# Hybrid pooling and attention layer with adaptive modulation and layer normalisation

A Trainium2 kernel in raw Bass, and a series of changes to it. Each change is traced through the code, then its result is given.

The kernel computes matrix products in three passes over a high and a low part of each operand: the scalar engine makes the high parts, the vector engine the low parts, and the tensor engine accumulates into the eight banks of `ps`. In its first phase, loop index `k` prepares row tile `k` while products run for `kt = k - LAG`. Two modulation columns are summed in `ps[:, 5]`, partly by `direct` and partly from `acc` in `mod_columns`; transposes of `x` go to bank 4 in `turn_first` and then to bank 5 in `turn_rest`, and the vector engine turns both banks into `u32`. Semaphores such as `u_made`, `mod_made`, `mod_done` and `x_turned` order the engines. Later phases run the gated projections, pooling, attention, output product and normalisation.

## The inputs

The reference program's inputs, by name, type and shape:

~~~text
x: float32 [1, 1024, 2048]
c: float32 [1, 2048]
w_ada: float32 [1, 2048, 6144]
b_ada: float32 [1, 6144]
w_in: float32 [1, 2048, 8704]
w_pool_grp: float32 [1, 4, 256, 256]
pool_scale: float32 [1, 1024]
sinks: float32 [1, 16]
w_pool_up: float32 [1, 1024, 2048]
w_attn_up: float32 [1, 1024, 2048]
w_out: float32 [1, 2048, 2048]
ln_g: float32 [1, 2048]
ln_b: float32 [1, 2048]
~~~

## The kernel

This version passes the check below. Parts that the changes do not touch are left out, as marked.

~~~python
from contextlib import ExitStack
import concourse.bass as bass
from concourse import mybir
F32 = mybir.dt.float32
F32R = mybir.dt.float32r
ALU = mybir.AluOpType
ACT = mybir.ActivationFunctionType
AX = mybir.AxisListType
P = 128
D = 2048
S = 1024
NK = D // P
POOL_WINDOWS = (2, 4, 8, 16)
PAD = 16
PW = 1024
AW = 1024
KVW = 256
HD = 64
BLK = 128
NB = S // BLK
QG = 4
OFF_PGATE = PW
OFF_Q = 2 * PW
OFF_K = OFF_Q + AW
OFF_V = OFF_K + KVW
OFF_AGATE = OFF_V + KVW
OFF_MERGE = OFF_AGATE + AW
ALPHA = 2.0 ** 0.25
EPS = 1e-5
MASKED = -1e30
GC = 256
HS = S // 2
NPAIR = 8
RING = 4
G_V, G_PIN, G_SILU, G_Q, G_MERGE, G_UP, G_OUT = 1, 2, 6, 14, 18, 34, 42
READ_UP = 4 * G_MERGE
OC = 512
NOUT = 8
DIRECT = 5
REST_AT = 1
LAG = 2
PASSES = ((0, 0), (0, 1), (1, 0))
def first_pair(g):
    return NPAIR * g + NPAIR
def first_out(og):
    return first_pair(G_OUT) + NK * og
def hybrid_layer(nc, x, c, w_ada, b_ada, w_in, w_pool_grp, pool_scale, sinks,
                 w_pool_up, w_attn_up, w_out, ln_g, ln_b, out):
    with ExitStack() as ctx:
        def sb(name, shape, dt=F32):
            return ctx.enter_context(nc.sbuf_tensor(name, shape, dt))
        def sem(name):
            return ctx.enter_context(nc.semaphore(name))
        def scratch(name, shape):
            return nc.dram_tensor(name, shape, F32, kind="Internal").ap()
        d_k = scratch("d_k", (KVW, S))
        d_v = scratch("d_v", (S, KVW))
        d_p = scratch("d_p", (PW, S))
        d_silu = scratch("d_silu", (PW + AW, S))
        d_q = scratch("d_q", (AW, S))
        d_tanh = scratch("d_tanh", (2 * D, S))
        d_y = scratch("d_y", (PW + AW, S))
        d_m = scratch("d_m", (D, S))
        d_gate = scratch("d_gate", (NK, P))
        with nc.sbuf_tensor("act_raw", [P, 2, NK, S], F32) as act_raw:
            pass
        act = sb("act", [P, 2, NK, S], F32R)
        wraw = sb("wraw", [P, RING, 2, GC])
        wsp = sb("wsp", [P, RING, 2, 2, GC], F32R)
        ident = sb("ident", [P, P])
        ones = sb("ones", [P, 1])
        mask = sb("mask", [P, 2 * BLK])
        csb = sb("csb", [P, 16])
        ctanh = sb("ctanh", [P, 16])
        bias_mod = sb("bias_mod", [P, NK, 2])
        bias_gate = sb("bias_gate", [P, NK])
        mod = sb("mod", [P, NK, 2])
        gcol = sb("gcol", [P, NK])
        pscale = sb("pscale", [P, 8])
        sink = sb("sink", [P, 16])
        corr = sb("corr", [P, 4, 16])
        small = sb("small", [P, 8, 4])
        stats = sb("stats", [P, 4, 4, 6])
        mv = sb("mv", [P, 4, 2])
        lnc = sb("lnc", [P, 8, 4])
        W1 = sb("W1", [P, 8256])
        with nc.sbuf_tensor("R2", [P, 5120], F32) as R2:
            pass
        with nc.sbuf_tensor("pooled", [P, 2, 2, S], F32R) as pooled, \
                nc.sbuf_tensor("wg", [P, 2, 2, 256], F32R) as wg:
            pass
        with nc.sbuf_tensor("qs", [P, 2, QG * BLK], F32R) as qs, \
                nc.sbuf_tensor("ks", [P, 2, 2 * BLK], F32R) as ks, \
                nc.sbuf_tensor("vz", [P, 2, 2, 2, P], F32R) as vz, \
                nc.sbuf_tensor("pt", [P, 2, 2, QG * BLK], F32R) as pt:
# ... lines 96 to 107 left out
        PB = PAD + S
# ... lines 109 to 127 left out
        ps = ctx.enter_context(nc.psum_tensor("ps", [P, 8, 512], F32))
# ... lines 129 to 135 left out
        c_tanh = sem("c_tanh")
        w_landed = [sem(f"w_landed{n}") for n in range(RING)]
        w_hi = sem("w_hi")
        w_lo = sem("w_lo")
        w_used = sem("w_used")
        x_landed = [sem(f"x_landed{n}") for n in range(2)]
        ada_landed = [[sem(f"ada_landed{n}_{s}") for s in range(2)] for n in range(4)]
        x_turned = sem("x_turned")
# ... lines 144 to 146 left out
        mod_made = sem("mod_made")
        u_made = sem("u_made")
        a_hi = sem("a_hi")
        a_lo = sem("a_lo")
# ... lines 151 to 213 left out
        tail_stored = sem("tail_stored")
        def wait(eng, s, value):
            if not isinstance(value, int) or value > 0:
                eng.wait_ge(s, value)
        ada_v = w_ada[0].rearrange("(t p) n -> p t n", p=P)
# ... lines 219 to 221 left out
        IN, PUP, AUP, OUT = range(4)
        ada_slot = [k % 4 if k < 12 else k % 2 for k in range(NK)]
        def ada_uses(k):
            return sum(ada_slot[m] == ada_slot[k] for m in range(k + 1))
        def ada_before(k):
            return max((m for m in range(k) if ada_slot[m] == ada_slot[k]), default=None)
        block = ctx.enter_context(nc.Block())
        @block.sync
        def _(sp):
            def load(q, slot, dst, src):
                wait(sp, w_lo, q - RING + 1)
                sp.dma_start(dst, src).then_inc(w_landed[slot], 16)
            def load_pair(g, j, which, col, k0):
                load(first_pair(g) + j, j % RING, wraw[:, j % RING], w_v[which][:, k0:k0 + 2, bass.ds(col, GC)])
            sp.dma_start(rows[0:16, 0, :], c[0].rearrange("(t p) -> t p", p=P)).then_inc(setup_in, 16)
            sp.dma_start(rows[0:48, 1, :], b_ada[0].rearrange("(t p) -> t p", p=P)).then_inc(setup_in, 16)
            sp.dma_start(rows[0:8, 2, :], pool_scale[0].rearrange("(t p) -> t p", p=P)).then_inc(setup_in, 16)
            sp.dma_start(sink[:], sinks[0].partition_broadcast(P)).then_inc(setup_in, 16)
            def load_ada(k):
                before = ada_before(k)
                for s, off in ((0, D), (1, 0)):
                    if before is not None:
                        sp.wait_ge(mod_done, 2 * before + s + 1)
                    sp.dma_start(ada_slots[ada_slot[k]][:, s], ada_v[:, :, off + k * P:off + (k + 1) * P]).then_inc(
                        ada_landed[ada_slot[k]][s], 16)
            load_ada(0)
            for k in range(NK):
                wait(sp, x_turned, k - 1)
                sp.dma_start(xb[:, k % 2], x_v[:, :, k * P:(k + 1) * P]).then_inc(x_landed[k % 2], 16)
                if k + 1 < NK:
                    load_ada(k + 1)
                if k % 2 == 0:
                    for n, off in ((k, OFF_K), (k + 1, OFF_V)):
                        load(n, n % RING, wraw[:, n % RING], w_v[IN][:, k:k + 2, off:off + GC])
            for j in range(NPAIR):
                load_pair(G_V, j, IN, OFF_V, 2 * j)
# ... lines 258 to 276 left out
            with sp.Fori(0, 8) as i:
                for j in range(NPAIR):
                    load_pair(i + G_UP, j, PUP if j < 4 else AUP, i * GC, 2 * (j % 4))
            def load_out(og, k, c):
                load(first_out(og) + k, k % RING, wraw[:, k % RING].rearrange("p k n -> p (k n)"),
                     w_out[0][k * P:(k + 1) * P, bass.ds(c * OC, OC)])
            with sp.Fori(0, 4) as i:
                for k in range(NK):
                    load_out(i, k, i)
            for chunk in range(3):
                for k in range(NK):
                    load_out(4 + chunk, k, chunk)
                    m = (chunk - 1) * NK + k - 3
                    if 0 <= m < NK:
                        wait(sp, late_lo, m - 1)
                        sp.dma_start(lateraw[:, m % 2], w_out[0][m * P:(m + 1) * P, 3 * OC:]).then_inc(
                            late_landed[m % 2], 16)
# ... lines 294 to 297 left out
        def _(pool):
            def start(dst, src):
                pool.sem_inc(pool_steps, 1)
                return pool.dma_start(dst, src)
# ... lines 302 to 312 left out
            def store_banks(dst, row, ready, count, src=stage):
                for b in range(4):
                    t, h = b // 2, b % 2
                    pool.wait_ge(ready, count + b + 1)
                    start(dst[bass.ds(row + t * P, P), h * HS:(h + 1) * HS], src[:, b]).then_inc(stored[b], 16)
# ... lines 318 to 347 left out
            def load_qkv(n, p, it):
                wait(pool, qkv_lo, it)
                first = isinstance(n, int) and n == 0
                for par in range(2):
                    src = d_q[(2 * p + par) * QG * HD:(2 * p + par + 1) * QG * HD, bass.ds(n * BLK, BLK)]
                    start(qraw[par * HD:(par + 1) * HD], src.rearrange("(g d) n -> d g n", d=HD)
                                   ).then_inc(q_landed, 16)
                if first:
                    start(kraw[:, BLK:], d_k[p * P:(p + 1) * P, 0:BLK]).then_inc(q_landed, 16)
                    start(vraw[:, 1], d_v[0:BLK, p * P:(p + 1) * P]).then_inc(q_landed, 16)
                else:
                    start(kraw, d_k[p * P:(p + 1) * P, bass.ds((n - 1) * BLK, 2 * BLK)]
                                   ).then_inc(q_landed, 16)
                    start(vraw, d_v[bass.ds((n - 1) * BLK, 2 * BLK), p * P:(p + 1) * P]
                                   .rearrange("(h k) n -> k h n", h=2)).then_inc(q_landed, 16)
            def load_asilu(n, p, it):
                wait(pool, yatt_made, it)
                for par in range(2):
                    r = PW + (2 * p + par) * QG * HD
                    start(asilu[par * HD:(par + 1) * HD],
                                   d_silu[r:r + QG * HD, bass.ds(n * BLK, BLK)].rearrange("(g d) n -> d g n", d=HD)
                                   ).then_inc(asilu_landed, 16)
            def store_yatt(n, p, it):
                pool.wait_ge(yatt_made, it + 1)
                for par in range(2):
                    r = PW + (2 * p + par) * QG * HD
                    start(d_y[r:r + QG * HD, bass.ds(n * BLK, BLK)].rearrange("(g d) n -> d g n", d=HD),
                                   yst[par * HD:(par + 1) * HD]).then_inc(yatt_stored, 16)
# ... lines 376 to 380 left out
            for b in range(4):
                pool.wait_ge(stored[b], 16 * G_MERGE)
            def merge_group(n, p, it, after):
                if after is not None:
                    load_qkv(*after)
                store_yatt(n, p, it)
                if after is not None:
                    load_asilu(*after)
                store_banks(d_tanh, it * GC, act_read, it * 4)
            merge_group(0, 0, 0, (0, 1, 1))
# ... lines 391 to 395 left out
            def load_fill(f, src, raw):
                wait(pool, a_lo, f - 1)
                start(raw[:, f % 2], src[(f % NK) * P:(f % NK + 1) * P, :]).then_inc(fill_landed[f % 2], 16)
            pool.wait_ge(ypool_stored, 16 * 16)
# ... lines 400 to 427 left out
            def store_out(cc):
                pool.wait_ge(zb_made, (cc + 1) * 4)
                cols = slice(cc * OC, (cc + 1) * OC)
                start(out_v[:, 0:4, cols], z[:, :, cols]).then_inc(out_stored[cc], 16)
                pool.wait_ge(out_stored[cc], 16)
                start(z[:, :, cols], x_v[:, 4:8, cols]).then_inc(x_in_z[cc], 16)
# ... lines 434 to 443 left out
            for cc in range(4):
                wait(pool, zb_made, (cc - 1) * 4)
                for s, src in ((0, ln_g), (1, ln_b)):
                    start(lngb[:, cc % 2, s], src[0, cc * OC:(cc + 1) * OC].partition_broadcast(P)
# ... lines 448 to 451 left out
            start(g_all, ln_g[0].partition_broadcast(P)).then_inc(gb_all_landed, 16)
            pool.wait_ge(w_lo, first_out(NOUT - 1))
            start(b_all, ln_b[0].partition_broadcast(P)).then_inc(gb_all_landed, 16)
            for t in range(4):
                parts = 4 if t == 3 else 2
                for n in range(parts):
                    w = D // parts
                    pool.wait_ge(zb_made, 16 + 4 * t + (n + 1) * 4 // parts)
                    start(out_v[:, 4 + t, n * w:(n + 1) * w], z[:, t, n * w:(n + 1) * w]).then_inc(tail_stored, 16)
        @block.tensor
        def _(pe):
            def product(dst, stat, mov, first, last, done=None, start=None, between=None):
                for n, (a, b) in enumerate(PASSES):
                    mm = nc.tensor.matmul(dst, stat(a), mov(b), start=first and n == 0, stop=last and n == 2)
                    if n == 0 and start is not None:
                        mm.then_inc(start, 1)
                    if n == 2 and done is not None:
                        mm.then_inc(done, 1)
                    if between is not None:
                        between()
            def begin_pair(g, j):
                pe.wait_ge(w_lo, first_pair(g) + (j + 1))
            def group_rows(g, reuse, nk=NK, j0=0, kt0=0, bank0=0, hooks=None, fill0=None):
                for k in range(nk):
                    j = j0 + k // 2
                    if k % 2 == 0:
                        begin_pair(g, j)
                    if hooks and k in hooks:
                        hooks[k]()
                    if fill0 is not None:
                        pe.wait_ge(a_lo, fill0 + kt0 + k + 1)
                    for b in range(4):
                        t, h = b // 2, b % 2
                        if k == 0:
                            reuse(b)
                        product(ps[:, bank0 + b, :],
                                lambda a: wsp[:, j % RING, a, k % 2, t * P:(t + 1) * P],
                                lambda a: act[:, a, kt0 + k, h * HS:(h + 1) * HS],
                                k == 0, k == nk - 1,
                                done=gemm_done if k == nk - 1 else None,
                                start=w_used if k % 2 == 0 and b == 0 else None)
            pe.wait_ge(consts, 5)
            pe.wait_ge(setup_in, 64)
            nc.tensor.transpose(ps[:, 7, 0:16], rows[0:16, 0, :], ident[0:16, 0:16])
            nc.tensor.transpose(ps[:, 7, 64:112], rows[0:48, 1, :], ident[0:48, 0:48])
            nc.tensor.transpose(ps[:, 7, 128:136], rows[0:8, 2, :], ident[0:8, 0:8]).then_inc(cols_t, 1)
            def turn_x(k, h):
                for t in range(4):
                    mm = nc.tensor.transpose(ps[:, 4 + h, t * P:(t + 1) * P], xb[:, k % 2, 4 * h + t, :], ident[:])
                return mm
            def v_step(k, t0, bank0, first_start, after=None):
                for t in range(4):
                    for n, (a, b) in enumerate(PASSES):
                        slot = first_start[1]
                        mm = nc.tensor.matmul(ps[:, bank0 + t // 2, (t % 2) * GC:(t % 2 + 1) * GC],
                                              act[:, a, k, (t0 + t) * P:(t0 + t + 1) * P],
                                              wsp[:, slot, b, k % 2, :], start=k == 0 and n == 0 and t % 2 == 0,
                                              stop=k == NK - 1 and n == 2, skip_group_check=True)
                        if n == 0 and t == 0 and first_start[0]:
                            mm.then_inc(w_used, 1)
                    if k == NK - 1 and t % 2 == 1:
                        mm.then_inc(gemm_done, 1)
                    if after is not None:
                        after(t)
            for k in range(NK + LAG):
                def direct(s, t):
                    if t == 0:
                        pe.wait_ge(ada_landed[ada_slot[k]][s], 16 * ada_uses(k))
                    nc.tensor.matmul(ps[:, 5, s:s + 1], ada_slots[ada_slot[k]][:, s, t, :], csb[:, t:t + 1],
                                     start=s == 0 and t == 0, stop=False, skip_group_check=True)
                def mod_columns():
                    for s in range(2):
                        pe.wait_ge(acc_made, 2 * k + s + 1)
                        if k == 0:
                            pe.wait_ge(ones_made, 1)
                        nc.tensor.matmul(ps[:, 5, s:s + 1], acc[:, k % 2, s, :], ones[:], start=False, stop=True,
                                         skip_group_check=True).then_inc(mod_done, 1)
                def turn_rest():
                    pe.wait_ge(mod_made, k + 1)
                    turn_x(k, 1).then_inc(x_turned, 1)
                columns = []
                if k < NK:
                    if k == 0:
                        pe.wait_ge(cols_c, 6)
                    columns = [(s, t) for s in range(2) for t in range(DIRECT)]
                def turn_first():
                    pe.wait_ge(x_landed[k % 2], 16 * (k // 2 + 1))
                    wait(pe, u_made, k)
                    turn_x(k, 0)
                def between():
                    if columns:
                        direct(*columns.pop(0))
                def after_v(t):
                    if t == 0:
                        while columns:
                            between()
                        mod_columns()
                    if t == REST_AT:
                        turn_rest()
                if k >= LAG:
                    kt = k - LAG
                    j = kt // 2
                    if kt % 2 == 0:
                        pe.wait_ge(w_lo, 2 * j + 1)
                    pe.wait_ge(a_lo, kt + 1)
                    for b in range(4):
                        t, h = b // 2, b % 2
                        product(ps[:, b, :],
                                lambda a: wsp[:, 2 * j % RING, a, kt % 2, t * P:(t + 1) * P],
                                lambda a: act[:, a, kt, h * HS:(h + 1) * HS],
                                kt == 0, kt == NK - 1, done=gemm_done if kt == NK - 1 else None,
                                start=w_used if kt and kt % 2 == 0 and b == 0 else None, between=between if b else None)
                        if k < NK and b == 0:
                            turn_first()
                    if kt % 2 == 0:
                        pe.wait_ge(w_lo, 2 * j + 2)
                    v_step(kt, 0, 6, (kt % 2 == 1, (2 * j + 1) % RING), after=after_v if k < NK else None)
                else:
                    turn_first()
                    while columns:
                        between()
                    mod_columns()
                    turn_rest()
            for k in range(NK):
                if k % 2 == 0:
                    begin_pair(G_V, k // 2)
                v_step(k, 4, 4, (k % 2 == 0, (k // 2) % RING))
            def after_dve(g):
                return lambda b: pe.wait_ge(dve_read, g * 4 + (b - 3))
            with pe.Fori(0, 4) as i:
                group_rows(i + G_PIN, after_dve(i + G_PIN))
            with pe.Fori(0, 8) as i:
                def gate_chunk(m):
                    def go():
                        pe.wait_ge(acc_made, 2 * i + (2 * NK + m + 1))
                        nc.tensor.matmul(ps[:, 6, m:m + 1], acc[:, m, 0, :], ones[:], start=True, stop=True
                                         ).then_inc(gmod_done, 1)
                    return go
                group_rows(i + G_SILU, after_dve(i + G_SILU), hooks={9: gate_chunk(0)})
                gate_chunk(1)()
            pe.wait_ge(gcol_made, 17)
            nc.tensor.transpose(ps[0:16, 7, 0:P], gcol[:], ident[:]).then_inc(grow_t, 1)
            with pe.Fori(0, 4) as i:
                def mixer():
                    pe.wait_ge(wg_lo, i + 1)
                    pe.wait_ge(pooled_lo, 2 * i + 2)
                    for b in range(4):
                        t, h = b // 2, b % 2
                        for kc in range(2):
                            product(ps[:, 4 + b, :],
                                    lambda a: wg[:, a, kc, t * P:(t + 1) * P],
                                    lambda a: pooled[:, a, kc, h * HS:(h + 1) * HS],
                                    kc == 0, kc == 1, done=mix_done if kc else None)
                group_rows(i + G_Q, after_dve(i + G_Q), hooks={12: mixer})
            def merge_group(n, p, it, reuse):
                first = isinstance(n, int) and n == 0
                halves = (1,) if first else (0, 1)
                keys = slice(BLK, 2 * BLK) if first else slice(0, 2 * BLK)
                def tidx(par, hf):
                    return 2 * it + par if first else 4 * it - 4 + (2 * par + hf)
                def scores(par):
                    def go():
                        if par == 0:
                            pe.wait_ge(qkv_lo, it + 1)
                        wait(pe, max_made, 2 * it + par)
                        rows_ = slice(par * HD, (par + 1) * HD)
                        for g in range(QG):
                            off = (g % 2) * 2 * BLK
                            product(ps[:, 4 + g // 2, off + keys.start:off + keys.stop],
                                    lambda a: qs[rows_, a, g * BLK:(g + 1) * BLK],
                                    lambda a: ks[rows_, a, keys], True, True,
                                    done=qk_done if g == QG - 1 else None)
                    return go
                def turn(par, hf):
                    def go():
                        pe.wait_ge(prob_made, 2 * it + par + 1)
                        wait(pe, pt_lo, tidx(par, hf))
                        for g in range(QG):
                            mm = nc.tensor.transpose(ps[:, 6, g * BLK:(g + 1) * BLK],
                                                     prob[:, par, g, hf * BLK:(hf + 1) * BLK], ident[:])
                        mm.then_inc(turned, 1)
                    return go
                def pv(par):
                    def go():
                        if par == 0:
                            wait(pe, yatt_made, it)
                        for hf in halves:
                            pe.wait_ge(pt_lo, tidx(par, hf) + 1)
                            product(ps[:, 7, :], lambda a: vz[:, a, par, hf, :], lambda a: pt[:, hf, a, :],
                                    par == 0 and hf == halves[0], par == 1 and hf == 1, done=pv_done)
                    return go
                def both(*f):
                    return lambda: [g() for g in f]
                hooks = {2: scores(0), 5: scores(1), 10: turn(0, 1), 14: turn(1, 1)}
                if first:
                    hooks |= {12: pv(0)}
                else:
                    hooks |= {8: turn(0, 0), 12: both(turn(1, 0), pv(0))}
                group_rows(it + G_MERGE, reuse, hooks=hooks)
                pv(1)()
            def after_act(it):
                return lambda b: pe.wait_ge(act_read, it * 4 + (b - 3))
# ... lines 654 to 659 left out
            def up_group(i, reuse_a, reuse_b, fill):
                group_rows(i + G_UP, reuse_a, nk=8, fill0=fill)
                group_rows(i + G_UP, reuse_b, nk=8, j0=4, kt0=8, bank0=4, fill0=fill)
            up_group(0, lambda b: pe.wait_ge(act_read, 61 + b), lambda b: pe.wait_ge(yatt_made, 2 * NB), NK)
            with pe.Fori(1, 8) as i:
                up_group(i, lambda b: pe.wait_ge(dve_read, i * 8 + (READ_UP - 8 + b + 1)),
                         lambda b: pe.wait_ge(dve_read, i * 8 + (READ_UP - 4 + b + 1)), None)
            def out_group(og, h, st):
                for k in range(NK):
                    pe.wait_ge(w_lo, first_out(og) + (k + 1))
                    if h == 0:
                        pe.wait_ge(a_lo, 2 * NK + k + 1)
                    for t in range(4):
                        if k == 0:
                            pe.wait_ge(dve_read, og * 4 + (READ_UP + 57 + t))
                        product(ps[:, 4 * st + t, :],
                                lambda a: act[:, a, k, h * HS + t * P:h * HS + (t + 1) * P],
                                lambda a: wsp[:, k % RING, a].rearrange("p k n -> p (k n)"),
                                k == 0, k == NK - 1, done=gemm_done if k == NK - 1 else None,
                                start=w_used if t == 0 else None)
            with pe.Fori(0, 2) as i:
                out_group(2 * i, 0, 0)
# ... lines 682 to 684 left out
            for t in range(4):
                pe.wait_ge(dve_read, (NOUT - 1) * 4 + (READ_UP + 57 + t))
                for k in range(NK):
                    if t == 0:
                        pe.wait_ge(late_lo, k + 1)
                    product(ps[:, 4 + t, :],
                            lambda a: act[:, a, k, HS + t * P:HS + (t + 1) * P],
                            lambda a: act[:, a, k, 0:HS],
                            k == 0, k == NK - 1, done=gemm_done if k == NK - 1 else None)
        @block.scalar
        def _(act_e):
            def hi_pair(q0, i):
                s = i % RING
                act_e.wait_ge(w_landed[s], q0 * (16 // RING) + 16 * (i // RING + 1))
                wait(act_e, w_used, q0 + (i - RING + 1))
                nc.scalar.copy(wsp[:, s, 0].rearrange("p k n -> p (k n)"),
                               wraw[:, s].rearrange("p k n -> p (k n)")).then_inc(w_hi, 1)
            def group(g, hooks=None):
                for i in range(NPAIR):
                    hi_pair(first_pair(g), i + 3)
                    if hooks and i in hooks:
                        hooks[i]()
            def out_group(og, hooks=None, last=False):
                for i in range(NK):
                    if not last or i + 3 < NK:
                        hi_pair(first_out(og), i + 3)
                    if hooks and i in hooks:
                        hooks[i]()
            act_e.wait_ge(cols_t, 1)
            nc.scalar.activation(ctanh[:], ps[:, 7, 0:16], ACT.Tanh, scale=0.5).then_inc(c_tanh, 1)
            act_e.wait_ge(cols_c, 6)
            for k in range(NK + 1):
                def ada_products(s):
                    if k < NK:
                        act_e.wait_ge(ada_landed[ada_slot[k]][s], 16 * ada_uses(k))
                        for t in range(DIRECT, 16):
                            w = ada_slots[ada_slot[k]][:, s, t, :]
                            ins = nc.scalar.activation(w, w, ACT.Identity, scale=csb[:, t:t + 1])
                        ins.then_inc(ada_mult, 1)
                ada_products(0)
                if k >= 1:
                    act_e.wait_ge(u_made, k)
                    nc.scalar.copy(act[:, 0, k - 1, :], u32).then_inc(a_hi, 1)
                ada_products(1)
# ... lines 729 to 737 left out
                def gate_mult(m):
                    def go():
                        act_e.wait_ge(agate_landed[m], i * 16 + 16)
                        for t in range(16):
                            ins = nc.scalar.activation(adag[:, m, t, :], adag[:, m, t, :], ACT.Identity,
                                                       scale=csb[:, t:t + 1])
                        ins.then_inc(gmult, 1)
                    return go
# ... lines 746 to 751 left out
                def split_wg():
                    act_e.wait_ge(wg_landed, i * 16 + 16)
                    nc.scalar.copy(wg[:, 0].rearrange("p c n -> p (c n)"),
                                   wgraw.rearrange("p c n -> p (c n)")).then_inc(wg_hi, 1)
                def split_pooled(kc):
                    def go():
                        act_e.wait_ge(win_made, 2 * i + (kc + 1))
                        nc.scalar.copy(pooled[:, 0, kc, :], win[1][:, PAD:]).then_inc(pooled_hi, 1)
                    return go
                group(i + G_Q, {0: split_wg, 2: split_pooled(0), 4: split_pooled(1)})
            def merge_group(n, p, it, extra={}):
                first = isinstance(n, int) and n == 0
                hfs = slice(1, 2) if first else slice(0, 2)
                keys = slice(BLK, 2 * BLK) if first else slice(0, 2 * BLK)
                def tidx(par, hf):
                    return 2 * it + par if first else 4 * it - 4 + (2 * par + hf)
                def split_qkv():
                    act_e.wait_ge(q_landed, it * 64 + 64)
                    if not first or it:
                        act_e.wait_ge(pv_done, 2 * it if first else 4 * it - 4)
                    nc.scalar.copy(qs[:, 0], qraw.rearrange("p g n -> p (g n)"))
                    nc.scalar.copy(ks[:, 0, keys], kraw[:, keys])
# ... lines 774 to 785 left out
                def pt_split(par, hf):
                    if first and hf == 0:
                        return
                    act_e.wait_ge(turned, tidx(par, hf) + 1)
                    if first:
                        wait(act_e, pv_done, tidx(par, hf))
                    else:
                        wait(act_e, pv_done, tidx(par, hf) - 1)
                    nc.scalar.copy(pt[:, hf, 0], ps[:, 6, :]).then_inc(pt_hi, 1)
                def step(i):
                    return lambda: [f() for f in {
                        0: [split_qkv], 2: [lambda: exps(0)], 3: [lambda: exps(1)],
                        4: [lambda: pt_split(0, 0)], 5: [lambda: pt_split(0, 1)],
                        6: [lambda: pt_split(1, 0)], 7: [lambda: pt_split(1, 1)]}.get(i, []) + extra.get(i, [])]
# ... lines 800 to 810 left out
            def fill_hi(f, raw, last_user):
                act_e.wait_ge(fill_landed[f % 2], 16 * (f // 2 - NK // 2 + 1))
                act_e.wait_ge(w_used, first_pair(last_user) + (f % NK) // 2 + 1)
                nc.scalar.copy(act[:, 0, f % NK, :], raw[:, f % 2]).then_inc(a_hi, 1)
            def y_fill(f):
                return lambda: fill_hi(f, yraw, G_UP - 1)
            def m_fill(f):
                return lambda: fill_hi(f, mraw, G_OUT - 1)
# ... lines 819 to 826 left out
            def square_root(n):
                act_e.wait_ge(var_made, n + 1)
                nc.scalar.activation(lnc[:, 1], lnc[:, 0], ACT.Sqrt).then_inc(std_made, 1)
            def late(k):
                def go():
                    act_e.wait_ge(late_landed[k % 2], 16 * (k // 2 + 1))
                    if k == 0:
                        act_e.wait_ge(w_used, first_out(4))
                    nc.scalar.copy(act[:, 0, k, 0:HS], lateraw[:, k % 2]).then_inc(late_hi, 1)
                return go
# ... lines 837 to 845 left out
        def _(dve):
            links = [0]
            def link(ins):
                links[0] += 1
                ins.then_inc(chain, 1)
                dve.wait_ge(chain, links[0])
            def lo_pair(q0, i):
                s = i % RING
                dve.wait_ge(w_hi, q0 + (i + 1))
                nc.vector.tensor_tensor(wsp[:, s, 1], wraw[:, s], wsp[:, s, 0].bitcast(F32),
                                        ALU.subtract).then_inc(w_lo, 1)
            def group(g, hooks=None):
                for i in range(NPAIR):
                    lo_pair(first_pair(g), i + 3)
                    if hooks and i in hooks:
                        hooks[i]()
            def out_group(og, hooks=None, last=False):
                for i in range(NK):
                    if not last or i + 3 < NK:
                        lo_pair(first_out(og), i + 3)
                    if hooks and i in hooks:
                        hooks[i]()
            nc.vector.memset(ones[:], 1.0).then_inc(ones_made, 1)
# ... lines 869 to 881 left out
            for k in range(NK + 1):
                def ada_sum(s):
                    if k < NK:
                        dve.wait_ge(ada_mult, 2 * k + s + 1)
                        nc.vector.tensor_reduce(acc[:, k % 2, s, :],
                                                ada_slots[ada_slot[k]][:, s, DIRECT:, :].rearrange("p t d -> p d t"),
                                                AX.X, ALU.add).then_inc(acc_made, 1)
                ada_sum(0)
# ... lines 890 to 894 left out
                if k < NK:
# ... lines 896 to 899 left out
                    for h in range(2):
                        ins = nc.vector.tensor_scalar(u32[:, h * HS:(h + 1) * HS], ps[:, 4 + h, :], mod[:, k, 0:1],
                                                      mod[:, k, 1:2], ALU.mult, ALU.add)
                    ins.then_inc(u_made, 1)
                if k % 2 == 1:
                    lo_pair(0, k - 1)
# ... lines 906 to 918 left out
            def copy_banks(g):
                for b in range(4):
                    dve.wait_ge(gemm_done, g * 4 + (1 + b))
                    dve.wait_ge(stored[b], g * 16)
                    nc.vector.tensor_copy(stage[:, b], ps[:, b, :]).then_inc(dve_read, 1)
# ... lines 924 to 927 left out
                def gate_sum(m):
                    dve.wait_ge(gmult, 2 * i + (m + 1))
                    nc.vector.tensor_reduce(acc[:, m, 0, :], adag[:, m].rearrange("p t d -> p d t"),
                                            AX.X, ALU.add).then_inc(acc_made, 1)
                def gate_col(m):
                    dve.wait_ge(gmod_done, 2 * i + (m + 1))
                    nc.vector.tensor_tensor(gcol[:, bass.ds(2 * i + m, 1)], ps[:, 6, m:m + 1],
                                            bias_gate[:, bass.ds(2 * i + m, 1)], ALU.add).then_inc(gcol_made, 1)
# ... lines 936 to 947 left out
            for g, w in enumerate(POOL_WINDOWS):
                def wg_split():
                    dve.wait_ge(wg_hi, g + 1)
                    nc.vector.tensor_tensor(wg[:, 1], wgraw, wg[:, 0].bitcast(F32), ALU.subtract).then_inc(wg_lo, 1)
                def pool_window(kc):
                    dve.wait_ge(p_landed, 16 * (g + 1))
                    wait(dve, pooled_lo, 2 * g + kc)
                    src, width, n = praw[:, kc], 1, g
                    while width < w:
                        dst = win[1] if n % 2 == 0 else win[0]
                        lo = 2 * width - 1
                        link(nc.vector.tensor_tensor(dst[:, lo:], src[:, lo:], src[:, lo - width:PB - width], ALU.add))
# ... lines 960 to 963 left out
                def pooled_split(kc):
                    dve.wait_ge(pooled_hi, 2 * g + kc + 1)
                    nc.vector.tensor_tensor(pooled[:, 1, kc], win[1][:, PAD:], pooled[:, 0, kc].bitcast(F32),
                                            ALU.subtract).then_inc(pooled_lo, 1)
                def mixed():
                    dve.wait_ge(ps_landed, 16 * (g + 1))
                    for b in range(4):
                        dve.wait_ge(mix_done, 4 * g + b + 1)
                        nc.vector.scalar_tensor_tensor(psilu[:, b], ps[:, 4 + b, :],
                                                       pscale[:, 2 * g + b // 2:2 * g + b // 2 + 1], psilu[:, b],
                                                       ALU.mult, ALU.mult).then_inc(mix_read, 1)
# ... lines 975 to 979 left out
            def merge_group(n, p, it, extra={}):
                first = isinstance(n, int) and n == 0
                hfs = slice(1, 2) if first else slice(0, 2)
                keys = slice(BLK, 2 * BLK) if first else slice(0, 2 * BLK)
                def tidx(par, hf):
                    return 2 * it + par if first else 4 * it - 4 + (2 * par + hf)
                def qkv_split():
                    dve.wait_ge(qkv_hi, it + 1)
# ... lines 988 to 1023 left out
                def pt_split(par, hf):
                    if first and hf == 0:
                        return
                    dve.wait_ge(pt_hi, tidx(par, hf) + 1)
                    nc.vector.tensor_tensor(pt[:, hf, 1], ps[:, 6, :], pt[:, hf, 0].bitcast(F32), ALU.subtract
                                            ).then_inc(pt_lo, 1)
                def step(i):
                    return lambda: [f() for f in {
                        0: [qkv_split], 2: [lambda: maxima(0)], 3: [lambda: maxima(1), lambda: normalise(0)],
                        4: [lambda: pt_split(0, 0), lambda: normalise(1)], 5: [lambda: pt_split(0, 1)],
                        6: [lambda: pt_split(1, 0)], 7: [lambda: pt_split(1, 1)]}.get(i, []) + extra.get(i, [])]
                group(it + G_MERGE, {i: step(i) for i in range(NPAIR)})
                dve.wait_ge(pv_done, 2 * it + 2 if first else 4 * it)
                dve.wait_ge(asilu_landed, it * 32 + 32)
                wait(dve, yatt_stored, it * 32)
                nc.vector.scalar_tensor_tensor(yst.rearrange("p g n -> p (g n)"), ps[:, 7, :], 0.5,
                                               asilu.rearrange("p g n -> p (g n)"), ALU.mult, ALU.mult
# ... lines 1041 to 1046 left out
            def fill_lo(f, raw):
                dve.wait_ge(a_hi, f + 1)
                nc.vector.tensor_tensor(act[:, 1, f % NK], raw[:, f % 2], act[:, 0, f % NK].bitcast(F32),
                                        ALU.subtract).then_inc(a_lo, 1)
            def y_fill(f):
                return lambda: fill_lo(f, yraw)
            def m_fill(f):
                return lambda: fill_lo(f, mraw)
            def gated(i, which):
                dve.wait_ge(tg_landed[which], i * 16 + 16)
                for b in range(4):
                    t, h = b // 2, b % 2
                    cs = slice(h * HS, (h + 1) * HS)
                    dve.wait_ge(gemm_done, i * 8 + (READ_UP + 64 + 4 * which + b + 1))
                    nc.vector.scalar_tensor_tensor(tgate[which][:, t, cs], tgate[which][:, t, cs], 1.0,
                                                   ps[:, 4 * which + b, :], ALU.add, ALU.mult).then_inc(dve_read, 1)
            def up_group(i, hooks):
                inner = hooks.get(4)
                group(i + G_UP, hooks | {4: lambda: (gated(i, 0), inner and inner())})
                gated(i, 1)
                dve.wait_ge(dve_read, i * 8 + (READ_UP + 8))
# ... lines 1068 to 1108 left out
            def scaled(t, cols, g):
                return nc.vector.scalar_tensor_tensor(z[:, t, cols], z[:, t, cols], mv[:, t, 0:1], g,
                                                      ALU.subtract, ALU.mult)
            def shifted(t, cols, b):
                nc.vector.scalar_tensor_tensor(z[:, t, cols], z[:, t, cols], lnc[:, 4, t:t + 1], b,
                                               ALU.mult, ALU.add).then_inc(zb_made, 1)
            def norm_scale(cc):
                def go():
                    dve.wait_ge(lngb_landed[cc % 2], 32 * (cc // 2 + 1))
                    for t in range(4):
                        ins = scaled(t, slice(cc * OC, (cc + 1) * OC), lngb[:, cc % 2, 0])
                    ins.then_inc(zg2_made, 1)
                return go
            def norm_shift(cc):
                def go():
                    dve.wait_ge(zg2_made, cc + 1)
                    for t in range(4):
                        shifted(t, slice(cc * OC, (cc + 1) * OC), lngb[:, cc % 2, 1])
                return go
            def late(k):
                def go():
                    dve.wait_ge(late_hi, k + 1)
                    nc.vector.tensor_tensor(act[:, 1, k, 0:HS], lateraw[:, k % 2], act[:, 0, k, 0:HS].bitcast(F32),
                                            ALU.subtract).then_inc(late_lo, 1)
                return go
# ... lines 1134 to 1157 left out
_INS = ["x", "c", "w_ada", "b_ada", "w_in", "w_pool_grp", "pool_scale", "sinks", "w_pool_up", "w_attn_up",
        "w_out", "ln_g", "ln_b"]
_OUT = ((1, S, D), "float32")
def kernel(**inputs):
# ... lines 1162 to 1167 left out
    for name in _INS:
        a = _np.ascontiguousarray(inputs[name])
        arrays[f"in_{name}_dram"] = a
        args.append(nc.dram_tensor(f"in_{name}_dram", a.shape, _mybir.dt.from_np(a.dtype), kind="ExternalInput").ap())
    args.append(nc.dram_tensor("out_0_dram", _OUT[0], _mybir.dt.from_np(_np.dtype(_OUT[1])), kind="ExternalOutput").ap())
# ... lines 1173 to 1176 left out
~~~

## The check

Each version is built for the chip and then run in the instruction-level simulator with its race detector on. The run must end, and the outputs must be finite and agree with the reference within bounds. A version can fail by a data race (a PSUM bank conflict among them), a semaphore race, a deadlock, NaN or inf, wrong values, a read of memory that it has not written, or a refusal by the build. The simulator fills memory that was never written with NaN and refuses most reads of bytes that still belong to an earlier tile.

## Change 1, to the kernel above

~~~diff
--- before.py
+++ after.py
@@ -499,7 +499,7 @@
                 for t in range(4):
                     mm = nc.tensor.transpose(ps[:, 4 + h, t * P:(t + 1) * P], xb[:, k % 2, 4 * h + t, :], ident[:])
                 return mm
-            def v_step(k, t0, bank0, first_start, after=None):
+            def v_step(k, t0, bank0, first_start, middle=None):
                 for t in range(4):
                     for n, (a, b) in enumerate(PASSES):
                         slot = first_start[1]
@@ -511,8 +511,8 @@
                             mm.then_inc(w_used, 1)
                     if k == NK - 1 and t % 2 == 1:
                         mm.then_inc(gemm_done, 1)
-                    if after is not None:
-                        after(t)
+                    if t == 1 and middle is not None:
+                        middle()
             for k in range(NK + LAG):
                 def direct(s, t):
                     if t == 0:
@@ -531,23 +531,16 @@
                     turn_x(k, 1).then_inc(x_turned, 1)
                 columns = []
                 if k < NK:
+                    pe.wait_ge(x_landed[k % 2], 16 * (k // 2 + 1))
+                    wait(pe, u_made, k)
+                    turn_x(k, 0)
                     if k == 0:
                         pe.wait_ge(cols_c, 6)
                     columns = [(s, t) for s in range(2) for t in range(DIRECT)]
-                def turn_first():
-                    pe.wait_ge(x_landed[k % 2], 16 * (k // 2 + 1))
-                    wait(pe, u_made, k)
-                    turn_x(k, 0)
                 def between():
-                    if columns:
-                        direct(*columns.pop(0))
-                def after_v(t):
-                    if t == 0:
-                        while columns:
-                            between()
-                        mod_columns()
-                    if t == REST_AT:
-                        turn_rest()
+                    for st in columns[:2]:
+                        direct(*st)
+                    del columns[:2]
                 if k >= LAG:
                     kt = k - LAG
                     j = kt // 2
@@ -560,14 +553,13 @@
                                 lambda a: wsp[:, 2 * j % RING, a, kt % 2, t * P:(t + 1) * P],
                                 lambda a: act[:, a, kt, h * HS:(h + 1) * HS],
                                 kt == 0, kt == NK - 1, done=gemm_done if kt == NK - 1 else None,
-                                start=w_used if kt and kt % 2 == 0 and b == 0 else None, between=between if b else None)
-                        if k < NK and b == 0:
-                            turn_first()
+                                start=w_used if kt and kt % 2 == 0 and b == 0 else None, between=between)
+                        if k < NK and b == 3:
+                            mod_columns()
                     if kt % 2 == 0:
                         pe.wait_ge(w_lo, 2 * j + 2)
-                    v_step(kt, 0, 6, (kt % 2 == 1, (2 * j + 1) % RING), after=after_v if k < NK else None)
+                    v_step(kt, 0, 6, (kt % 2 == 1, (2 * j + 1) % RING), middle=turn_rest if k < NK else None)
                 else:
-                    turn_first()
                     while columns:
                         between()
                     mod_columns()
~~~

The tensor engine's `turn_x(k, 0)` moves to the top of iteration `k`, `between` issues up to two `direct` products per call in all four banks, `mod_columns` follows bank 3, and `turn_rest` runs midway through `v_step`. Two things are to be checked: whether every `direct` write to `ps[:, 5]` follows the `u_made` wait, and whether `columns` is empty before `mod_columns` closes the sums.

The vector engine fills `u32` from `ps[:, 4 + h, :]`, and the instruction with `h` equal to 1, the one that reads bank 5, carries `ins.then_inc(u_made, 1)`. In the diff `wait(pe, u_made, k)` stands at the top of iteration `k`, and `direct` is reached only through `between`, later in the same stream. Each write to `ps[:, 5]` thus follows the read for `k - 1`; at `k = 0` no such read exists. The wait can end, because the transposes that read needs were issued by `turn_rest` in iteration `k - 1`.

`DIRECT = 5` puts 10 entries in `columns`. `product` calls `between` after each of three passes in four banks: 12 calls with room for 24 entries. The fifth call, in bank 1, empties the list, and `mod_columns` comes after bank 3. Iterations 0 and 1 use `while columns:`.

Of one iteration's column products, only `direct(0, 0)` has `start` true. The Trainium skill's PSUM page says that this clears the written bits of the whole bank, so column 1's first product overwrites and all later ones add. Each column's sum is complete when its own product raises `mod_done`.

Verdict: it passes the check.

Result: the version passed the check.

## Change 2, on top of change 1

~~~diff
--- before.py
+++ after.py
@@ -36,7 +36,8 @@
 READ_UP = 4 * G_MERGE
 OC = 512
 NOUT = 8
-DIRECT = 5
+DIRECT = 6
+TURN_AT = 0
 REST_AT = 1
 LAG = 2
 PASSES = ((0, 0), (0, 1), (1, 0))
@@ -511,7 +512,7 @@
                             mm.then_inc(w_used, 1)
                     if k == NK - 1 and t % 2 == 1:
                         mm.then_inc(gemm_done, 1)
-                    if t == 1 and middle is not None:
+                    if t == REST_AT and middle is not None:
                         middle()
             for k in range(NK + LAG):
                 def direct(s, t):
@@ -531,16 +532,16 @@
                     turn_x(k, 1).then_inc(x_turned, 1)
                 columns = []
                 if k < NK:
+                    if k == 0:
+                        pe.wait_ge(cols_c, 6)
+                    columns = [(s, t) for s in range(2) for t in range(DIRECT)]
+                def turn_first():
                     pe.wait_ge(x_landed[k % 2], 16 * (k // 2 + 1))
                     wait(pe, u_made, k)
                     turn_x(k, 0)
-                    if k == 0:
-                        pe.wait_ge(cols_c, 6)
-                    columns = [(s, t) for s in range(2) for t in range(DIRECT)]
                 def between():
-                    for st in columns[:2]:
-                        direct(*st)
-                    del columns[:2]
+                    if columns:
+                        direct(*columns.pop(0))
                 if k >= LAG:
                     kt = k - LAG
                     j = kt // 2
@@ -554,12 +555,15 @@
                                 lambda a: act[:, a, kt, h * HS:(h + 1) * HS],
                                 kt == 0, kt == NK - 1, done=gemm_done if kt == NK - 1 else None,
                                 start=w_used if kt and kt % 2 == 0 and b == 0 else None, between=between)
+                        if k < NK and b == TURN_AT:
+                            turn_first()
                         if k < NK and b == 3:
                             mod_columns()
                     if kt % 2 == 0:
                         pe.wait_ge(w_lo, 2 * j + 2)
                     v_step(kt, 0, 6, (kt % 2 == 1, (2 * j + 1) % RING), middle=turn_rest if k < NK else None)
                 else:
+                    turn_first()
                     while columns:
                         between()
                     mod_columns()
~~~

`DIRECT` becomes 6, `between` issues one `direct` product per call from bank 0 on, and `turn_first`, holding the `x_landed` and `u_made` waits, runs after bank `TURN_AT`. Two things are to be checked: whether all twelve `direct` products are issued before `mod_columns`, and whether the vector engine's reads of `ps[:, 5]` for the previous `u32` are finished before the first `direct` writes there.

`DIRECT = 6` gives `columns` 12 entries. In iterations 2 to 15, `between` is called after each of three passes in four banks, 12 calls that pop one entry each. `mod_columns` follows the last of them, and iterations 0 and 1 drain the list with `while columns:`. This place holds.

For `k = 2` the vector engine's `tensor_scalar` with `h` equal to 1 reads the transposes that `turn_rest` wrote to `ps[:, 5]`, and raises `u_made` to 3. Meanwhile the tensor engine finishes `v_step` and enters `k = 3`, `kt = 1`. `kt % 2` is 1, so the one wait ahead of bank 0 is `pe.wait_ge(a_lo, kt + 1)`, value 2, which covers `act` tiles 0 and 1; that read makes tile 2.

Bank 0's passes then issue `direct(0, 0)`, `direct(0, 1)` and `direct(0, 2)` into `ps[:, 5, 0:1]`, with `ada_landed` as the only further wait. `turn_first`, with its wait for `u_made` at 3, comes after them. Nothing orders these writes against the read of bank 5 on the same partitions. The Trainium skill's PSUM page describes such an overlap as a collision, in which the reader mostly gets wrong data.

Verdict: it fails with a data race.

Result: the version failed with a data race.

~~~text
PsumBankConflict: PSUM bank conflict (core 0): DVE READ(ps) and the earlier PE WRITE(ps) both use PSUM bank 5, partitions 0-31, and nothing orders them: the earlier instruction is PE instruction #99 and engine DVE is only synchronized with PE instructions through #87. Two engines may not access one 2048-byte PSUM bank within the same 32-partition quadrant at the same time, reads included and whether or not their bytes overlap (here partitions 0-127 on PE and 0-127 on DVE): the bank is one single-ported RAM per partition and the hardware does not arbitrate. On trn2 the NEFF runs to completion and NRT reports TRAINIUM_NC_ERROR_TYPE_PSUM_COLLISION (NRT_EXEC_COMPLETED_WITH_ERR, code 1004), a colliding read can return corrupted data and a colliding Activation or DVE write is mostly dropped; measured for every pairing of a PE write, an Activation read or write and a DVE read or write in one block, clean across quadrants and across banks. Order the two with a semaphore wait, or put them on different banks. (neuron-cc's scheduler fences such pairs, in a pass concourse does not run; Tile serializes the accesses to each PSUM bank.)
[cut]
~~~

## Change 3, on top of change 1

~~~diff
--- before.py
+++ after.py
@@ -36,8 +36,7 @@
 READ_UP = 4 * G_MERGE
 OC = 512
 NOUT = 8
-DIRECT = 5
-REST_AT = 1
+DIRECT = 6
 LAG = 2
 PASSES = ((0, 0), (0, 1), (1, 0))
 def first_pair(g):
~~~

`DIRECT` goes from 5 to 6, moving one more row tile of each modulation column from the scalar and vector engines to `direct`, and the constant `REST_AT` is deleted. Two things are to be checked: whether no remaining code reads `REST_AT`, and whether the `between` calls of one iteration issue all twelve `direct` products before `mod_columns`.

In the version it starts from, `v_step` tests `if t == 1 and middle is not None:`, with a literal, and is called with `middle=turn_rest if k < NK else None`. `after_v`, whose line `if t == REST_AT:` read the constant, is no longer there. `turn_rest` is therefore placed after the second row tile by a number in the line itself, and deleting the name leaves it and its `mod_made` wait in place.

`columns` now holds 2 × 6 = 12 entries. `product` calls `between` after each of three passes in each of four banks, and a call takes two entries, so six calls, those of banks 0 and 1, empty the list. The six later calls slice an empty list, and `mod_columns` stands after bank 3. All twelve follow `wait(pe, u_made, k)` at the top of the iteration.

The same constant bounds `range(DIRECT, 16)` in `ada_products` and `DIRECT:` in `ada_sum`. Those take tiles 6 to 15 and `direct` takes 0 to 5, sixteen in all, and the scalar engine's in-place writes miss every tile that `direct` reads.

Verdict: it passes the check.

Result: the version passed the check.
